# Two transformer blocks with split-precision matmuls, mixed attention and gated feed-forward

A Trainium2 kernel in Tile, and a series of changes to it. Each change is traced through the code, then its result is given.

Activations are kept transposed as eight [128, 512] tiles `x0` to `x7`. Most fp32 matmul operands are split into a high and a low `F32R` tile, and `mm3` issues three products per step into PSUM, while weights stream through `wraw` and the kept weight tiles. Generators added by `self.add` and `self.dense` trace the vector, scalar and Pool work around the matmuls, and `pin` chains every tensor-engine instruction to the one before it, advancing an estimated clock `self.pt`. `bridge` splits the last output tiles of a projection into two 256-column halves, so that the `chain` of each half (norm sums, residual update, `h[k]`) runs beside matmuls. Working tiles come from numbered slots handed out by `W` and from named tags, so a new tile waits until the earlier tile in its slot has been read for the last time.

## The inputs

The reference program's inputs, by name, type and shape:

~~~text
x: float32 [1, 512, 1024]
norm_mix_pre_g: float32 [1, 1024]
w_in: float32 [1, 1024, 5120]
w_branch_a: float32 [1, 512, 1024]
w_branch_b: float32 [1, 512, 1024]
lam_q1: float32 [1, 64]
lam_k1: float32 [1, 64]
lam_q2: float32 [1, 64]
lam_k2: float32 [1, 64]
diff_subln_g: float32 [1, 128]
w_out: float32 [1, 1024, 1024]
norm_mix_post_g: float32 [1, 1024]
norm_ffn_pre_g: float32 [1, 1024]
w_gate: float32 [1, 1024, 2816]
w_up: float32 [1, 1024, 2816]
w_down: float32 [1, 2816, 1024]
norm_ffn_post_g: float32 [1, 1024]
c_2: float32 [1, 1024]
w_ada_2: float32 [1, 1024, 6144]
b_ada_2: float32 [1, 6144]
norm1_g_2: float32 [1, 1024]
w_in_2: float32 [1, 1024, 3088]
gla_w_gate_2: float32 [1, 16, 256]
gla_b_gate_2: float32 [1, 256]
gla_norm_g_2: float32 [1, 128]
q_norm_g_2: float32 [1, 64]
k_norm_g_2: float32 [1, 64]
w_out_2: float32 [1, 1024, 1024]
norm2_g_2: float32 [1, 1024]
w_up_2: float32 [1, 1024, 5632]
conv_w_2: float32 [1, 3, 5632]
conv_b_2: float32 [1, 5632]
w_down_2: float32 [1, 2816, 1024]
~~~

## The kernel

This version passes the check below. Parts that the changes do not touch are left out, as marked.

~~~python
from collections import deque
from contextlib import ExitStack
import numpy as np
import concourse.bass as bass
import concourse.tile as tile
from concourse import mybir
from concourse.masks import make_identity
F32 = mybir.dt.float32
F32R = mybir.dt.float32r
AF = mybir.ActivationFunctionType
ALU = mybir.AluOpType
NOSYNC = mybir.DependencyInfo(mybir.DependencyClass.NoSync, mybir.DependencyReason.DATA)
S = 512
D = 1024
KT = D // 128
TB = S // 128
DFF = 2816
FT = DFF // 128
SCALE = 0.125
LAM_INIT = 0.2
NSLOT = 52
OFF = [0, 128, 384, 768]
PW = 1280
LEVELS = (64, 32, 16, 8, 4, 2, 1)
NTILES = 976 + 784
NCHUNK = -(-NTILES // 8)
VEC_COLS = {}
# ... lines 28 to 35 left out
NVEC = _n
USTR = 0.108
class Done:
    def __init__(self):
        self.at = None
class Task:
    def __init__(self, gen, done=None):
        self.gen, self.ready, self.need, self.acq, self.done = gen, 0.0, None, None, done
class Item:
    def __init__(self, gen, gate=None, done=None):
        self.gen, self.gate, self.done = gen, gate, done
class Emitter:
# ... lines 48 to 61 left out
    def nm(self, s):
        self.uid += 1
        return f"{s}_{self.uid}"
    def t(self, pool, shape, dt, tag, bufs=None):
        kw = {} if bufs is None else {"bufs": bufs}
        return pool.tile(shape, dt, name=self.nm(tag), tag=tag, **kw)
    def phase(self, order=range(NSLOT)):
        self.slot, self.turn, self.free = {}, {}, list(order)
        self.pfree, self.pslot, self.res["prob"] = [0, 1, 2], {}, 3
    def W(self, tag, dt=F32, b=1, shape=(128, 512)):
        n = self.turn[tag] = self.turn.get(tag, -1) + 1
        key = (tag, n % b)
        if key not in self.slot:
            self.slot[key] = self.free.pop(0)
        return self.t(self.work, list(shape), dt, f"w{self.slot[key]}")
    def prob(self):
        i = self.pfree.pop(0)
        p = self.t(self.work, [128, PW], F32, f"p{i}")
        self.pslot[id(p)] = i, p
        return p
    def drop(self, p):
        self.pfree.append(self.pslot.pop(id(p))[0])
        self.res["prob"] += 1
    def vec(self, name, i=0):
        o, _ = VEC_COLS[name]
        return self.vecs[:, o + i:o + i + 1]
    def bank(self, tag="mm"):
        return self.psum.tile([128, 512], F32, name=self.nm(tag), tag=tag,
                              bufs={"mm": 2, "s": 2, "pt": 2, "y": 1, "pc": 1}[tag])
    def sub(self, out, full, hi, eng=None):
        (eng or self.nc.vector).tensor_tensor(out=out, in0=full, in1=hi, op=ALU.subtract)
    def pin(self, i, us):
        if self.prev_pe is not None:
            self.tc.add_manual_dep(i.ins, self.prev_pe.ins.name, NOSYNC, reason="order")
        self.prev_pe = i
        self.pt += us
    def mm(self, out, lhsT, rhs, start, stop):
        n = int(np.prod(rhs.shape[1:]))
        us = max(0.106, 0.216 * n / 512) if rhs.dtype == F32R else max(0.5, 1.14 * n / 512)
        self.pin(self.nc.tensor.matmul(out, lhsT=lhsT, rhs=rhs, start=start, stop=stop), us)
    def tr(self, out, in_):
        self.pin(self.nc.tensor.transpose(out, in_, self.ident), USTR)
    def mm3(self, out, l, r, first=True, last=True):
        self.mm(out, l[0], r[0], first, False)
        self.mm(out, l[0], r[1], False, False)
        self.mm(out, l[1], r[0], False, last)
    def add(self, gen, done=None):
        self.tasks.append(Task(gen, done))
    def dense(self, gen, gate=None):
        d = Done()
        self.fill.append(Item(gen, gate, d))
        return d
# ... lines 114 to 184 left out
    def _raw(self, c):
        if c < NCHUNK and c not in self.raws:
            raw = self.t(self.wp, [128, 1024], F32, "wraw", 2)
            self.nc.sync.dma_start(out=raw, in_=self.a["w"][c])
            self.raws[c] = raw
# ... lines 190 to 215 left out
    def kstep(self, ps, w, m, k, rhs, first, last):
        self.mm3(ps, self.wt((w, k, m)), rhs, first, last)
# ... lines 218 to 232 left out
    def now(self, w, m, rhs, evac, between=None):
        for k, _ in enumerate(self.mtile(None, w, m, rhs, evac)):
            if between is not None:
                between(k)
    def colsum(self, ps, sq, first=True, last=True, c=0, tbs=range(TB)):
        for tb in tbs:
            for i in range(2):
                o = (tb - tbs[0]) * 128
                self.mm(ps[:, 8 * c + 2 * tb:8 * c + 2 * tb + 2], sq[i][:, o:o + 128], self.ones2,
                        first and tb == tbs[0] and i == 0, last and tb == tbs[-1] and i == 1)
    def parts(self, full, dst=None):
        hi, lo = dst or (self.t(self.sm, [128, 512], F32R, t, 1)[:, :full.shape[1]] for t in ("sqh", "sql"))
        self.nc.scalar.copy(hi, full)
        self.sub(lo, full, hi)
        return hi, lo
    def squares(self, x):
        return self.parts(self.square(x))
    def gather(self, acc, sq):
        if acc is None:
            return sq
        self.nc.gpsimd.tensor_tensor(out=acc, in0=acc, in1=sq, op=ALU.add)
        return acc
    def after(self, ins, first):
        self.tc.add_manual_dep(ins.ins, first.ins.name, NOSYNC, reason="order")
    def sums(self, ps, n=1, tbs=range(TB)):
        v = ps[:, :8 * n].rearrange("p (c t u) -> p c t u", c=n, u=2)[:, :, tbs[0]:tbs[-1] + 1, 0]
        return v[:, 0] if n == 1 else v
    def power(self, v):
        n = v.shape[1]
        r = self.t(self.sm, [128, n], F32, "rr")
        self.nc.gpsimd.tensor_tensor(out=r, in0=v, in1=self.mhalf[:, :n], op=ALU.pow)
        return r
    def rstd(self, ss, n, count, eps):
        v = self.t(self.sm, [128, n], F32, "rv")
        self.nc.vector.tensor_scalar(v, ss, 1.0 / count, eps, op0=ALU.mult, op1=ALU.add)
        return self.power(v)
    def bcast(self, r, tag="pt"):
        ps = self.bank(tag)
        for tb in range(r.shape[1]):
            self.tr(ps[:, tb * 128:(tb + 1) * 128], r[:, tb:tb + 1].to_broadcast([128, 128]))
        return ps
    def bcast_sb(self, r, slot=None, tag="pt"):
        ps = self.bcast(r, tag)
        o = self.t(self.sm, [128, 512], F32, "rbc", 1) if slot is None else slot
        self.nc.vector.tensor_copy(o, ps)
        return o
    def square(self, x, sq=None):
        if sq is None:
            sq = self.t(self.sm, [128, 512], F32, "sq", 2)[:, :x.shape[1]]
        self.nc.scalar.activation(sq, x, AF.Square)
        return sq
    def hpair(self, k):
        return [self.t(self.hp, [128, 512], F32R, f"{t}{k}") for t in ("hh", "hl")]
    def split(self, full, dst):
        self.nc.scalar.copy(dst[0], full)
        self.sub(dst[1], full, dst[0])
        return dst
    def scaled_split(self, x, g, dst):
        nc = self.nc
        hh, hl = dst
        nc.scalar.activation(hh, x, AF.Copy, scale=g)
        nc.vector.scalar_tensor_tensor(out=hl, in0=x, scalar=g, in1=hh, op0=ALU.mult, op1=ALU.subtract)
        return hh, hl
    def qk_pair(self, q32, k32):
# ... lines 297 to 311 left out
        return tq, tk, kl
    def v_parts(self, ps, rb=None, dst=None):
        nc = self.nc
        v32 = self.W("v32", F32, 1)
# ... lines 316 to 364 left out
    def av(self, y, j, v, cols, ph, pl):
        qs = slice(128 * j, 512)
        c = slice(128 * j + cols.start, 128 * j + cols.stop)
        self.mm3(y[:, qs], (v[0][:, c], v[1][:, c]), (ph[:, qs], pl[:, qs]), j == 0, j == TB - 1)
# ... lines 369 to 390 left out
    def block1_mix(self):
# ... lines 392 to 409 left out
        if True:
            T = self.W
# ... lines 412 to 425 left out
            def e_v(box):
                def f(ps):
                    box["v"], g = self.v_parts(ps, rbx["b"])
                    self.add(g, box["vd"])
                return f
            def e_gate(m):
                def f(ps):
                    g = (self.t(self.xp, [128, 512], F32, f"x{m}") if m < 8 else T(f"gb{m - 8}"))
                    nc.vector.tensor_tensor(out=g, in0=ps, in1=rbx["b"], op=ALU.mult)
                    gates[m] = g
                return f
            def bias_tile(s):
                b = T("bias", F32, 2)
                nc.gpsimd.tensor_scalar(b, self.dmast, float(s / SCALE), None, op0=ALU.mult)
                return b
# ... lines 441 to 513 left out
            def evacs():
                rbx["b"] = self.bcast_sb(r)
                e_q(box[0], "q")(ps[0])
                box[0]["kd"] = Done()
                box[0]["kd"].at = self.pt + 1.0 + e_q(box[0], "k")(ps[1])
# ... lines 519 to 543 left out
            def over(j):
                ds = att[2 * j:2 * j + 2] if j < 4 else att[4 + j:5 + j]
                return all(d.at is not None for d in ds)
            ng = 0
            def more_gates(n):
                nonlocal ng
                for _ in range(min(n, 16 - ng)):
                    self.dense(self.mtile(None, "w_in", 24 + ng, h, e_gate(ng)))
                    ng += 1
# ... lines 553 to 566 left out
            def e_a(m):
                def f(ps):
                    g = gates[m]
                    nc.scalar.activation(g, g, AF.Sigmoid)
                    nc.vector.tensor_tensor(out=g, in0=g, in1=ps, op=ALU.mult)
                return f
            def e_b(m):
                def f(ps):
                    g, ga = gates[8 + m], gates[m]
                    nc.scalar.activation(g, g, AF.Sigmoid)
                    nc.vector.tensor_tensor(out=g, in0=g, in1=ps, op=ALU.mult)
                    nc.vector.tensor_tensor(out=ga, in0=ga, in1=g, op=ALU.add)
                    mg[m] = self.split(ga, [T(*t) for t in mgt[2 * m:2 * m + 2]])
                return f
            for m in range(8):
                self.dense(self.mtile(None, "w_a", m, ya, e_a(m)),
                           lambda: all(over(j) for j in range(4)) and not any(g is None for g in gates))
            for m in range(8):
                self.dense(self.mtile(None, "w_b", m, yb, e_b(m)), lambda: all(over(j) for j in range(8)))
            self.pump()
        return mg
    def bridge(self, w, rhs, g, slots, evac, chain, cols, h, tags=("mm", "s", "s", "y")):
        n = len(rhs)
        base = len(self.order)
        assert base % 4 == 0 and 8 * n % 4 == 0
        end = (base + 8 * n) // 4
        for i in list(range((base + n * (8 - g)) // 4, end - 4)) + list(range(end, end + 8)):
            self.keep[i] = (slots.pop(0), slots.pop(0))
        whole = slice(0, 512)
        ps = self.kouter([(w, m) for m in range(4)], rhs)
        for m in range(4):
            evac(m, whole, ps[m])
        for m in range(4, 8 - g):
            self.now(w, m, rhs, lambda ps: evac(m, whole, ps))
        kept = {}
        done = [[Done() for _ in range(KT)] for _ in range(2)]
        def half(m, t):
            c = slice(256 * t, 256 * t + 256)
            ps = self.bank()
            for k in range(n):
                if t == 0:
                    kept[m, k] = self.wt((w, k, m))
                self.mm3(ps[:, c], kept[m, k], [r[:, c] for r in rhs[k]], k == 0, k == n - 1)
                yield 0.0
            if m < 7:
                evac(m, c, ps)
            else:
                self.add(chain(t, c, ps, done[t]))
        out = []
        def after():
            for i in range(4):
                out.append(self.bank(tags[i]))
            for t in range(2):
                c = slice(256 * t, 256 * t + 256)
                for k in range(KT):
                    yield done[t][k]
                    for i, (w2, m2) in enumerate(cols):
                        if t == 0:
                            kept[m2, w2, k] = self.wt((w2, k, m2))
                        self.mm3(out[i][:, c], kept[m2, w2, k], [r[:, c] for r in h[k]], k == 0, k == KT - 1)
                    yield 0.0
        for t in range(2):
            for m in range(8 - g, 8):
                self.dense(half(m, t))
        self.dense(after())
        self.pump()
        return out
    def block1_rest(self, mg):
# ... lines 635 to 637 left out
        if True:
            T = self.W
            x = [self.t(self.xp, [128, 512], F32, f"x{k}") for k in range(KT)]
            for k in range(KT):
                nc.gpsimd.dma_start(out=x[k], in_=a["xT"][k])
            fs = [T(f"al{m + 14}") for m in range(8)]
            acc, acc2 = T("ah21"), T("al5")
            sqs = {}
            h = [None] * 8
            def fevac(m, c, ps):
                nc.scalar.activation(fs[m][:, c], ps[:, c], AF.Copy, scale=self.vec("g_mix_post", m))
            def evac(m, c, ps):
                if m not in sqs:
                    sqs[m] = acc if m == 0 else T(f"ah{18 + m % 3}")
                sq = self.square(ps[:, c], sqs[m][:, c])
                fevac(m, c, ps)
                if m:
                    self.gather(acc[:, c], sq)
            def chain(t, c, ps, done):
                tbs = range(2 * t, 2 * t + 2)
                sq = self.square(ps[:, c])
                fevac(7, c, ps)
                nc.vector.tensor_tensor(out=sq, in0=sq, in1=acc[:, c], op=ALU.add)
                sq = self.parts(sq)
                yield 2.0
                pc = self.bank("pc")
                self.colsum(pc, sq, tbs=tbs)
                r = self.rstd(self.sums(pc, 1, tbs), 2, D, 1e-6)
                yield 2.0
                pb = self.bcast(r)[:, :256]
                for k in range(KT):
                    eng = nc.vector if k < 3 else nc.gpsimd
                    f, xk = fs[k][:, c], x[k][:, c]
                    nc.vector.tensor_tensor(out=f, in0=f, in1=pb, op=ALU.mult)
                    eng.tensor_tensor(out=xk, in0=xk, in1=f, op=ALU.add)
                    if t == 0:
                        h[k] = self.hpair(k)
                    self.scaled_split(xk, self.vec("g_ffn_pre", k), [p[:, c] for p in h[k]])
                    if k == 0:
                        self.square(xk, acc2[:, c])
                    else:
                        if t == 0:
                            sqs[8 + k] = T(f"al{2 + k % 3}")
                        self.gather(acc2[:, c], self.square(xk, sqs[8 + k][:, c]))
                    done[k].at = self.pt + 1.8
                    yield 0.8
            slots = [(f"ah{i}", F32R) for i in range(14, 18)]
            slots += [(f"{t}{i}", F32R) for i in range(6, 14) for t in ("ah", "al")]
            ps = self.bridge("w_out", mg, 3, slots, evac, chain,
                             [("w_gate", 0), ("w_up", 0), ("w_gate", 1), ("w_up", 1)], h)
            pc = self.bank("pc")
            self.colsum(pc, self.parts(acc2))
            ssx = self.t(self.sm, [128, 4], F32, "ssx")
            nc.vector.tensor_copy(ssx, self.sums(pc))
            r = self.rstd(ssx, 4, D, 1e-6)
            rbx = {}
            act = []
            def e_gate(box):
                def e(ps):
                    g = T("g", F32, 2)
                    nc.vector.tensor_tensor(out=g, in0=ps, in1=rbx["b"], op=ALU.mult)
                    sg = T("sg", F32, 2)
                    nc.scalar.activation(sg, g, AF.Sigmoid)
                    nc.gpsimd.tensor_tensor(out=g, in0=g, in1=sg, op=ALU.mult)
                    box.append(g)
                return e
# ... lines 704 to 714 left out
            def evacs():
                rbx["b"] = self.bcast_sb(r)
                for m in range(2):
                    box = []
                    e_gate(box)(ps[2 * m])
                    e_up(box)(ps[2 * m + 1])
            box = []
            for k, _ in enumerate(self.mtile(self.bank("pt"), "w_gate", 2, h, e_gate(box))):
                if k == 4:
                    evacs()
            self.now("w_up", 2, h, e_up(box))
            cond = self.t(self.work, [128, PW], F32, "p0")[:, :1024]
            nc.sync.dma_start(out=cond, in_=a["c"])
            sg = self.t(self.work, [128, PW], F32, "p1")[:, :1024]
            nc.scalar.activation(sg, cond, AF.Sigmoid)
            self.after(nc.vector.tensor_tensor(out=cond, in0=cond, in1=sg, op=ALU.mult), self.dve)
            junk = T("junk", mybir.dt.bfloat16, shape=[128, 1024])
            ni = 0
            for m in range(3, FT):
# ... lines 734 to 736 left out
                while ni < min(48, 3 * (m - 2)):
                    wa = self.t(self.work, [128, PW], F32, f"p{1 + ni % 2}")[:, :1024]
                    nc.sync.dma_start(out=wa, in_=a["w_ada"][ni])
                    nc.vector.scalar_tensor_tensor(
                        out=junk, in0=wa, scalar=1.0, in1=cond, op0=ALU.mult, op1=ALU.mult,
                        accum_out=self.mod[:, ni:ni + 1])
                    ni += 1
            o = VEC_COLS["b_ada"][0]
            nc.vector.tensor_tensor(out=self.mod, in0=self.mod, in1=self.vecs[:, o:o + 48], op=ALU.add)
            for i, g in ((0, "g_n1"), (1, "g_n2")):
                o = VEC_COLS[g][0]
                nc.vector.scalar_tensor_tensor(
                    out=self.gm[:, 8 * i:8 * i + 8], in0=self.mod[:, 24 * i + 8:24 * i + 16], scalar=1.0,
                    in1=self.vecs[:, o:o + 8], op0=ALU.add, op1=ALU.mult)
            old = [self.slot[t + str(m), 0] for m in range(FT) for t in ("ah", "al")]
            self.phase([i for i in range(NSLOT) if i not in old] + old)
            fs = [self.t(self.work, [128, PW], F32, f"p{i}") for i in range(3)]
            fs = [t[:, 512 * i:512 * i + 512] for t in fs for i in range(2)]
            fs += [self.t(self.sm, [128, 512], F32, t, 1) for t in ("rbc", "dm")]
            acc = [T("gq0"), T("gq1"), T("gk0")]
            h = [None] * 8
            def evac(m, c, ps):
                sq = self.square(ps, None if m else acc[0])
                nc.scalar.activation(fs[m], ps, AF.Copy, scale=self.vec("g_ffn_post", m))
                g2 = self.gsq[:, m:m + 1]
                if m == 0:
                    nc.vector.tensor_scalar(acc[1], sq, g2, None, op0=ALU.mult)
                    nc.vector.tensor_tensor(out=acc[2], in0=fs[m], in1=x[m], op=ALU.mult)
                else:
                    nc.vector.scalar_tensor_tensor(out=acc[1], in0=sq, scalar=g2, in1=acc[1],
                                                   op0=ALU.mult, op1=ALU.add)
                    self.gather(acc[0], sq)
                    t = T("gk1")
                    nc.vector.tensor_tensor(out=t, in0=fs[m], in1=x[m], op=ALU.mult)
                    self.gather(acc[2], t)
            def chain(t, c, ps, done):
                tbs = range(2 * t, 2 * t + 2)
                sq = self.square(ps[:, c])
                f = fs[7][:, c]
                nc.scalar.activation(f, ps[:, c], AF.Copy, scale=self.vec("g_ffn_post", 7))
                a0, a1, a2 = (v[:, c] for v in acc)
                nc.vector.tensor_tensor(out=a0, in0=a0, in1=sq, op=ALU.add)
                tt = T("gk1")[:, c]
                nc.vector.tensor_tensor(out=tt, in0=f, in1=x[7][:, c], op=ALU.mult)
                nc.vector.scalar_tensor_tensor(out=a1, in0=sq, scalar=self.gsq[:, 7:8], in1=a1,
                                               op0=ALU.mult, op1=ALU.add)
                nc.vector.tensor_tensor(out=a2, in0=a2, in1=tt, op=ALU.add)
                d = [self.t(self.sm, [128, 512], F32R, t, b) for t, b in (("sqh", 1), ("sql", 1), ("sq", 2))]
                d = [(d[0][:, :256], d[1][:, :256]), (d[0][:, 256:], d[1][:, 256:]), (d[2][:, :256], d[2][:, 256:])]
                d = [self.parts(v, p) for v, p in zip((a0, a1, a2), d)]
                yield 4.0
                pc = self.bank("pc")
                for i in range(3):
                    self.colsum(pc, d[i], i == 0, i == 2, i, tbs)
                pv = self.t(self.sm, [128, 3, 2], F32, "pv")
                nc.vector.tensor_copy(pv, self.sums(pc, 3, tbs))
                r = self.rstd(pv[:, 0], 2, D, 1e-6)
                t1 = self.t(self.sm, [128, 2], F32, "t1")
                nc.vector.tensor_tensor(out=t1, in0=pv[:, 1], in1=r, op=ALU.mult)
                nc.vector.scalar_tensor_tensor(out=t1, in0=pv[:, 2], scalar=2.0, in1=t1, op0=ALU.mult,
                                               op1=ALU.add)
                nc.vector.tensor_tensor(out=t1, in0=t1, in1=r, op=ALU.mult)
                nc.vector.tensor_tensor(out=t1, in0=t1, in1=ssx[:, 2 * t:2 * t + 2], op=ALU.add)
                r2 = self.rstd(t1, 2, D, 1e-6)
                yield 2.0
                pb = self.bcast(r)[:, :256]
                def update(k):
                    eng = nc.vector if k < 2 else nc.gpsimd
                    f, xk = fs[k][:, c], x[k][:, c]
                    nc.vector.tensor_tensor(out=f, in0=f, in1=pb, op=ALU.mult)
                    self.pool = eng.tensor_tensor(out=xk, in0=xk, in1=f, op=ALU.add)
                update(0)
                update(1)
                yield 1.0
                pb2 = self.bcast(r2)[:, :256]
                for k in range(KT):
                    if k + 2 < KT:
                        update(k + 2)
                    if t == 0:
                        h[k] = self.hpair(k)
                    self.ada(k, x[k][:, c], pb2, 0, [p[:, c] for p in h[k]], fs[k][:, c])
                    done[k].at = self.pt + 1.8
                    yield 0.8
            slots = [(t, F32R) for t in ("c64", "c128", "c256", "A0")]
            slots += [(t, F32R, 2) for t in ("tq0", "tq1", "tk0", "tk1") for _ in range(2)]
            slots += [(f"{t}{i}", F32R) for i in range(4) for t in ("yah", "yal")]
            ps = self.bridge("w_down", act, 1, slots, evac, chain, [("w_in2", m) for m in range(4)], h)
        return x, h, ps
    def ada(self, k, x, rb, i, dst, t=None):
        nc = self.nc
        if t is None:
            t = self.t(self.sm, [128, 512], F32, "sq", 2)[:, :x.shape[1]]
        nc.vector.tensor_tensor(out=t, in0=x, in1=rb, op=ALU.mult)
        nc.scalar.activation(t, t, AF.Identity, scale=self.gm[:, 8 * i + k:8 * i + k + 1],
                             bias=self.mod[:, 24 * i + k:24 * i + k + 1])
        self.split(t, dst)
    def headsum(self, ps, sq):
        for tb in range(TB):
            for i in range(2):
                self.mm(ps[:, 2 * tb:2 * tb + 2], sq[i][:, tb * 128:(tb + 1) * 128], self.hsel, i == 0, i == 1)
    def block2_mix(self, x, h, ps):
        nc, a, tc = self.nc, self.a, self.tc
        T = self.W
        xd = self.t(self.dp, [8, 128, 512], F32, "xd")
        for k in range(KT):
            nc.sync.dma_start(out=xd[k], in_=x[k])
        if True:
            X = lambda k, dt=F32: self.t(self.xp, [128, 512], dt, f"x{k}")
# ... lines 845 to 856 left out
            def e_g(l, p, sc, w):
                o = T(f"{w}{p}")
                def f(ps):
                    nc.scalar.activation(o, ps, AF.Copy, scale=sc)
                    l[p] = o
                return f
            graw = T("E", F32, 2)[:, :128]
            nc.sync.dma_start(out=graw, in_=a["w2_low"])
            wh, wl = self.split(graw, [T(t, F32R)[:, :128] for t in ("A2", "A3")])
            pg = self.bank("y")
            for k in range(KT):
                c = slice(16 * k, 16 * k + 16)
                self.mm3(pg[:16], (wh[:, c], wl[:, c]), h[k], k == 0, k == KT - 1)
            wga = T("c64")[:16, :256]
            nc.sync.dma_start(out=wga, in_=a["w2_gate"])
            praw = self.prob()
            lraw = praw[:, :896]
            nc.sync.dma_start(out=lraw, in_=a["lmask"])
            lncm = self.t(self.sm, [128, 512], F32, "rbc", 1)
            nc.sync.dma_start(out=lncm, in_=a["lncm"])
            self.dmast = self.t(self.sm, [128, 512], F32, "dm", 1)
            nc.sync.dma_start(out=self.dmast, in_=a["dmast"])
            glr = T("A1")[:16]
            nc.scalar.copy(glr, pg[:16])
            for i, (l, p, sc, w) in enumerate(((gq, 0, 0.125, "gq"), (gq, 1, 0.125, "gq"),
                                               (gk, 0, 1.0, "gk"), (gk, 1, 1.0, "gk"))):
                e_g(l, p, sc, w)(ps[i])
            lmask = T("lmask", mybir.dt.uint8, shape=[128, 7, 128])
            lm = nc.gpsimd.tensor_copy(lmask.rearrange("p a b -> p (a b)"), lraw)
            self.after(lm, self.pool)
            self.res["prob"] -= 1
            self.drop(praw)
            pad = [[T(f"pad{i}{b}", F32R) for i in range(4)] for b in range(2)]
            for b in range(2):
                for t in pad[b]:
                    self.after(nc.gpsimd.memset(t.bitcast(F32), 0.0), self.pool)
            def decay():
                yield 1.0
                es = []
                for p in range(2):
                    ps = self.bank("s")
                    self.mm(ps, wga[:, 128 * p:128 * p + 128], glr, True, True)
                    z = la[p] = X(4 + p)
                    nc.vector.tensor_scalar(z, ps, self.vec("b_gate", p), None, op0=ALU.add)
                    e = T(f"A{2 + p}")
                    nc.vector.scalar_tensor_tensor(out=e, in0=z, scalar=-1.0, in1=z, op0=ALU.mult, op1=ALU.min)
                    es.append(e)
                for e in es:
                    nc.scalar.activation(e, e, AF.Exp)
                for p, e in enumerate(es):
                    nc.scalar.activation(e, e, AF.Ln, bias=self.ones[:, :1])
                    nc.vector.scalar_tensor_tensor(out=la[p], in0=la[p], scalar=0.0, in1=e, op0=ALU.min,
                                                   op1=ALU.subtract)
                    lad[p].at = self.pt + 5.0
            def e_gv(hd):
                def f(ps):
                    dst = (X(2 * hd, F32R), X(2 * hd + 1, F32R)) if hd < 2 else None
                    gv[hd], g = self.v_parts(ps, dst=dst)
                    self.add(g, gvd[hd])
                return f
            def e_gr(j):
                def f(ps):
                    g = X((4, 6, 7, 5)[j])
                    nc.scalar.copy(g, ps)
                    gr[j] = g
                return f
            def silu():
                for d in grd:
                    yield d
                for j in range(4):
                    e = T("E", F32, 2)
                    nc.scalar.activation(e, gr[j], AF.Sigmoid)
                    nc.vector.tensor_tensor(out=gr[j], in0=gr[j], in1=e, op=ALU.mult)
                silud.at = self.pt
            def gla(p):
                yield lad[p]
# ... lines 933 to 935 left out
                for n in (64, 128, 256):
# ... lines 937 to 940 left out
                    cs[n] = c
                scan[p].at = self.pt
                def halves(t, s):
                    return t.rearrange("p (n h s) -> p n h s", h=2, s=s)
                def decayed(s):
# ... lines 946 to 949 left out
                    ref = cv[:, :, 0, s - 1:s].to_broadcast([128, n, s])
                    nc.gpsimd.tensor_tensor(out=ev[:, :, 0], in0=ref, in1=cv[:, :, 0], op=ALU.subtract)
                    if s >= 64:
                        nc.vector.tensor_copy(ev[:, :, 1], cv[:, :, 1])
                    else:
                        nc.gpsimd.tensor_tensor(out=ev[:, :, 1], in0=cv[:, :, 1], in1=ref, op=ALU.subtract)
                    nc.scalar.activation(e, e, AF.Exp, scale=1.0 / 16.0)
                    nc.gpsimd.tensor_tensor(out=ev[:, :, 0], in0=ev[:, :, 0], in1=kv[:, :, 0], op=ALU.mult)
                    nc.vector.tensor_tensor(out=ev[:, :, 1], in0=ev[:, :, 1], in1=qv[:, :, 1], op=ALU.mult)
                    return e
# ... lines 960 to 965 left out
                def near(s, b):
                    e = decayed(s)
                    kh, kl, qh, ql = pad[b]
                    ek, k0, k1 = (halves(t, s)[:, :, 0] for t in (e, kh, kl))
                    nc.scalar.copy(k0, ek)
                    self.sub(k1, ek, k0)
                    for hd in range(2):
# ... lines 973 to 977 left out
                        self.sub(q1, eq, q0)
                    return pad[b]
                def prod(ps, xx, e, kc, pick, first):
                    own = slice(64 * e, 64 * e + 64)
                    self.mm3(ps, [t[own, kc] for t in xx], [pick(t[own]) for t in xx], first, True)
                xx = near(LEVELS[0], 0)
                yield "sq"
                t = T("E", F32, 2)
                nc.gpsimd.tensor_tensor(out=t, in0=q, in1=k, op=ALU.mult)
                t = self.parts(t)
                yield 5.5
                pd = self.bank("pc")
                self.headsum(pd, t)
                self.res["sq"] += 1
                dg = self.t(self.sm, [128, 8], F32, "dg")
                nc.vector.tensor_copy(dg, pd[:, :8])
                A = [T(f"A{2 * p}"), T(f"A{2 * p + 1}")]
# ... lines 995 to 1053 left out
            def gla_norm(hd, o):
# ... lines 1055 to 1067 left out
                ov[hd] = o
            def qk_norm(w, f, box, done):
                yield "sq"
                sq = self.squares(f)
# ... lines 1072 to 1087 left out
                if "q" in box and "k" in box:
                    box["qk"] = self.qk_pair(box["q"], box["k"])
                    yield 5.0
                    done.at = self.pt
            def e_a(w, box, done):
                def f(ps):
                    o = T(f"{w}32")
                    nc.scalar.copy(o, ps)
                    self.add(qk_norm(w, o, box, done))
                return f
            def e_av(box):
                def f(ps):
                    box["v"], g = self.v_parts(ps)
                    self.add(g, box["vd"])
                return f
            def dilated(j, e, box):
# ... lines 1104 to 1106 left out
                nc.vector.scalar_tensor_tensor(
                    out=b, in0=self.dmast, scalar=float(2.0 ** -(2 * j + e + 1) / SCALE), in1=lncm,
                    op0=ALU.mult, op1=ALU.add)
                o = []
# ... lines 1111 to 1119 left out
                yield from self.att_v(p, box["v"], slice(64 * e, 64 * e + 64), y[:64])
                if ya[j] is None:
                    ya[j] = T(f"yah{j}", F32R), T(f"yal{j}", F32R)
                own = slice(64 * e, 64 * e + 64)
# ... lines 1124 to 1129 left out
            def pair(j):
                yield qkd[j]
                for e in range(2):
                    self.add(dilated(j, e, box[j]), att[2 * j + e])
            def dense(m, ev, gate=None):
                return self.dense(self.mtile(None, "w_in2", m, h, ev), gate)
            def made(*ds):
                return lambda: all(d.at is not None for d in ds)
            self.add(decay())
            self.add(gla(0))
# ... lines 1140 to 1143 left out
            def d_gv(i, *g):
                dense(4 + i, e_gv(i), made(*g))
            def d_gr(i, *g):
                grd[i] = dense(8 + i, e_gr(i), made(*g))
            def d_qk(i, *g):
                if i:
                    g += (qkd[i - 1],)
                dense(12 + i, e_a("q", box[i], qkd[i]), made(*g))
                dense(16 + i, e_a("k", box[i], qkd[i]), made(*g))
            def d_v(i, *g):
                dense(20 + i, e_av(box[i]), made(*g))
# ... lines 1155 to 1171 left out
            for hd in range(4):
                yg[hd] = self.split(ov[hd], [T(f"pad{i}{hd % 2}", F32R) for i in (0, 1)] if hd < 2 else
                                    [T(f"pad{i}{hd % 2}", F32R) for i in (2, 3)])
            self.mixed = yg + ya
            x = [self.t(self.xp, [128, 512], F32, f"x{k}") for k in range(KT)]
            for k in range(KT):
                nc.gpsimd.dma_start(out=x[k], in_=xd[k])
        return x
    def block2_rest(self, x):
# ... lines 1181 to 1183 left out
        if True:
            T = self.W
            acc = T("ah21")
            sqs = {}
            h = [None] * 8
            def evac(m, c, ps):
                xm = x[m][:, c]
                nc.vector.scalar_tensor_tensor(out=xm, in0=ps[:, c], scalar=self.mod[:, 16 + m:17 + m], in1=xm,
                                               op0=ALU.mult, op1=ALU.add)
                if m == 7:
                    return self.square(xm)
                if m not in sqs:
                    sqs[m] = acc if m == 0 else T(f"ah{18 + m % 3}")
                sq = self.square(xm, sqs[m][:, c])
                if m:
                    self.gather(acc[:, c], sq)
            def chain(t, c, ps, done):
                tbs = range(2 * t, 2 * t + 2)
                sq = evac(7, c, ps)
                nc.vector.tensor_tensor(out=sq, in0=sq, in1=acc[:, c], op=ALU.add)
                sq = self.parts(sq)
                yield 2.4
                pc = self.bank("pc")
                self.colsum(pc, sq, tbs=tbs)
                r = self.rstd(self.sums(pc, 1, tbs), 2, D, 1e-6)
                yield 2.0
                pb = self.bcast(r)[:, :256]
                for k in range(KT):
                    if t == 0:
                        h[k] = self.hpair(k)
                    self.ada(k, x[k][:, c], pb, 1, [p[:, c] for p in h[k]])
                    done[k].at = self.pt + 1.6
                    yield 0.6
            slots = [(f"ah{i}", F32R) for i in range(14, 18)]
            slots += [(f"{t}{i}", F32R) for i in range(6, 14) for t in ("ah", "al")]
            ps = self.bridge("w_out2", self.mixed, 3, slots, evac, chain,
                             [("w_up2", 0), ("w_up2", FT), ("w_up2", 1), ("w_up2", FT + 1)], h)
            act = []
            def conv(box, c, w):
                def e(ps):
                    u = T(w, F32, 2)
                    nc.scalar.activation(u, ps, AF.Identity, scale=self.vec("cw2", c), bias=self.vec("cb", c))
                    nc.vector.scalar_tensor_tensor(out=u[:, 1:], in0=ps[:, :511], scalar=self.vec("cw1", c),
                                                   in1=u[:, 1:], op0=ALU.mult, op1=ALU.add)
                    nc.vector.scalar_tensor_tensor(out=u[:, 2:], in0=ps[:, :510], scalar=self.vec("cw0", c),
                                                   in1=u[:, 2:], op0=ALU.mult, op1=ALU.add)
                    box.append(u)
                    if len(box) < 2:
                        sg = T("sg", F32, 2)
                        nc.scalar.activation(sg, u, AF.Sigmoid)
                        nc.gpsimd.tensor_tensor(out=u, in0=u, in1=sg, op=ALU.mult)
                        return
                    nc.vector.tensor_tensor(out=u, in0=u, in1=box[0], op=ALU.mult)
# ... lines 1237 to 1242 left out
            for m in range(FT):
                box = []
                for i, c in enumerate((m, FT + m)):
                    e = conv(box, c, ("cg", "cv")[i])
                    if m < 2:
                        e(ps[2 * m + i])
                    else:
                        self.now("w_up2", c, h, e)
            def last(m):
                def e(ps):
                    nc.vector.scalar_tensor_tensor(out=x[m], in0=ps, scalar=self.mod[:, 40 + m:41 + m], in1=x[m],
                                                   op0=ALU.mult, op1=ALU.add)
                    nc.sync.dma_start(out=a["outT"][m], in_=x[m])
                return e
            for m in range(8):
                self.now("w_down2", m, act, last(m))
    def run(self):
        nc, tc, a = self.nc, self.tc, self.a
        with ExitStack() as es:
            pool = lambda n, b=1, **kw: es.enter_context(tc.tile_pool(name=n, bufs=b, **kw))
            self.cp = pool("const")
            self.sm = pool("small", 4)
            self.wp = pool("weights")
            self.xp = pool("x")
            self.dp = pool("spill", space=bass.MemoryType.DRAM)
            self.hp = pool("h")
            self.work = pool("work")
            self.psum = pool("psum", space=bass.MemoryType.PSUM)
            C = lambda shape, tag, dt=F32: self.t(self.cp, shape, dt, tag)
            self.vecs = C([128, NVEC], "vecs")
            self.dmast = self.t(self.sm, [128, 512], F32, "dm", 1)
            self.ident = C([128, 128], "ident")
            make_identity(nc, self.ident)
            self.ones = C([128, 2], "ones")
            nc.vector.memset(self.ones, 1.0)
            self.one256 = C([128, 256], "one256")
            nc.gpsimd.memset(self.one256, 1.0)
            self.ones2 = C([128, 2], "ones2", F32R)
            nc.vector.tensor_copy(self.ones2, self.ones)
            hsel = C([128, 2], "hself")
            nc.vector.memset(hsel, 0.0)
            nc.vector.memset(hsel[0:64, 0:1], 1.0)
            nc.vector.memset(hsel[64:128, 1:2], 1.0)
            self.hsel = C([128, 2], "hsel", F32R)
            nc.vector.tensor_copy(self.hsel, hsel)
            self.mhalf = C([128, 16], "mhalf")
# ... lines 1289 to 1296 left out
    def prepare(self):
        pass
def stream(inp, order):
# ... lines 1300 to 1305 left out
    out = np.zeros((NCHUNK, 128, 8, 128), np.float32)
    for i, (w, k, m) in enumerate(order):
        c, o = divmod(i, 8)
        out[c, :, o] = src[w][128 * k:128 * k + 128, 128 * m:128 * m + 128]
    return out.reshape(NCHUNK, 128, 1024)
def layout(g):
# ... lines 1312 to 1318 left out
    vs += [col(np.tile(g[n][0], 2)) for n in ("q_norm_g_2", "k_norm_g_2")]
# ... lines 1320 to 1327 left out
    d = (np.arange(512)[None, :] - np.arange(128)[:, None] - 384)
    o["dmast"] = np.where(d <= 0, d, -1e30).astype(np.float32)
    t = -d
    cnt = ((t >= 0) & (t <= 128)).astype(int) + ((t >= 0) & (t % 4 == 0)) + ((t >= 0) & (t % 16 == 0))
# ... lines 1332 to 1337 left out
OUTS = {"outT": ((8, 128, 512), F32)}
def program(inputs):
# ... lines 1340 to 1343 left out
    a = {k: nc.dram_tensor(k, v.shape, mybir.dt.from_np(v.dtype), kind="ExternalInput").ap()
         for k, v in arrays.items()}
    a["w"] = nc.dram_tensor("w", (NCHUNK, 128, 1024), F32, kind="ExternalInput").ap()
    for k, (s, d) in OUTS.items():
        a[k] = nc.dram_tensor(k, s, d, kind="ExternalOutput").ap()
# ... lines 1349 to 1353 left out
def kernel(**inputs):
    from concourse.bass_utils import run_bass_kernel_spmd
    nc, arrays = program(inputs)
    r = run_bass_kernel_spmd(nc, [arrays], core_ids=[0])
    y = r.results[0]["outT"].reshape(1024, 512)
    return np.ascontiguousarray(y.T)[None]
~~~

## The check

Each version is built for the chip and then run in the instruction-level simulator with its race detector on. The run must end, and the outputs must be finite and agree with the reference within bounds. A version can fail by a data race (a PSUM bank conflict among them), a semaphore race, a deadlock, NaN or inf, wrong values, a read of memory that it has not written, or a refusal by the build. The simulator fills memory that was never written with NaN and refuses most reads of bytes that still belong to an earlier tile. Tile gives a tile its slot at its first write; tiles of one tag take their slots in the order in which the code first writes them, while other ready work may be reordered; a deadlock over slots is found when the kernel is built.

## Change 1, to the kernel above

~~~diff
--- before.py
+++ after.py
@@ -874,8 +874,6 @@
             nc.sync.dma_start(out=lraw, in_=a["lmask"])
             lncm = self.t(self.sm, [128, 512], F32, "rbc", 1)
             nc.sync.dma_start(out=lncm, in_=a["lncm"])
-            self.dmast = self.t(self.sm, [128, 512], F32, "dm", 1)
-            nc.sync.dma_start(out=self.dmast, in_=a["dmast"])
             glr = T("A1")[:16]
             nc.scalar.copy(glr, pg[:16])
             for i, (l, p, sc, w) in enumerate(((gq, 0, 0.125, "gq"), (gq, 1, 0.125, "gq"),
@@ -887,9 +885,11 @@
             self.res["prob"] -= 1
             self.drop(praw)
             pad = [[T(f"pad{i}{b}", F32R) for i in range(4)] for b in range(2)]
+            zero = T("E", F32, 2)
+            self.after(nc.gpsimd.memset(zero, 0.0), self.pool)
             for b in range(2):
-                for t in pad[b]:
-                    self.after(nc.gpsimd.memset(t.bitcast(F32), 0.0), self.pool)
+                for i, t in enumerate(pad[b]):
+                    nc.gpsimd.tensor_copy(t, zero)
             def decay():
                 yield 1.0
                 es = []
~~~

The reload of `self.dmast` under tag `dm` in `block2_mix` is removed, and the `pad` tiles are zeroed by `tensor_copy` from a `zero` tile in the `E` rotation. Two things are to be checked: whether the tile that `self.dmast` names still owns the `dm` slot when `dilated` reads it, and whether the extra `E` turn leaves every other `E` tile its slot until its last read.

`run` makes `self.dmast` under tag `dm`, which has one slot. In `block1_rest`, `fs += [self.t(self.sm, [128, 512], F32, t, 1) for t in ("rbc", "dm")]` makes `fs[6]` an `rbc` tile and `fs[7]` a second `dm` tile, first written by the `AF.Copy` activation on `f` in `chain`. With the reload gone, `dilated` reads the tile from `run`, as `in0=self.dmast` beside `in1=lncm`. So `fs[7]` needs a slot that is released only after `dilated`.

`lncm` needs the single `rbc` slot, held by `fs[6]` until `update(6)` and `ada` at `k` = 6. Those need `pb`, made from `pv`, which copies all three sums, the third over `a2`. `a2` takes in `tt`, the product of `fs[7]` and `x[7]`. The circle is closed: `fs[7]`, `dm`, `dilated`, `lncm`, `rbc`, `fs[6]`, `a2`, `fs[7]`.

`zero` takes turn 1 of `E` after `graw` at turn 0. Its eight readers wait for no later `E` tile, so that place adds no circle. The kernel stops at `dm`.

Verdict: it deadlocks.

Result: the version deadlocked.

~~~text
DeadlockException: Deadlock detected!
Tile p0_1601_7476 (needed by I-7477, InstDMACopy from kernel.py::874) is waiting for a slot of tag 'p0' of pool 'work' (bufs=1); all of that tag's slots are held by p0_1388_6101.
Tile rbc_1602_7478 (needed by I-7479, InstDMACopy from kernel.py::876) is waiting for a slot of tag 'rbc' of pool 'small' (bufs=1); all of that tag's slots are held by rbc_1391_6104.
Tile dm_1392_6105 (needed by I-6919, InstActivation from kernel.py::776) is waiting for a slot of tag 'dm' of pool 'small' (bufs=1); all of that tag's slots are held by dm_2_79.
Tile wraw_1594_7301 (needed by I-7302, InstDMACopy from kernel.py::188) is waiting for a slot of tag 'wraw' of pool 'weights' (bufs=2); all of that tag's slots are held by wraw_1580_7199, wraw_1589_7255.
[cut]
~~~

## Change 2, to the kernel above

~~~diff
--- before.py
+++ after.py
@@ -750,13 +750,13 @@
                     in1=self.vecs[:, o:o + 8], op0=ALU.add, op1=ALU.mult)
             old = [self.slot[t + str(m), 0] for m in range(FT) for t in ("ah", "al")]
             self.phase([i for i in range(NSLOT) if i not in old] + old)
-            fs = [self.t(self.work, [128, PW], F32, f"p{i}") for i in range(3)]
-            fs = [t[:, 512 * i:512 * i + 512] for t in fs for i in range(2)]
-            fs += [self.t(self.sm, [128, 512], F32, t, 1) for t in ("rbc", "dm")]
-            acc = [T("gq0"), T("gq1"), T("gk0")]
+            low = [self.t(self.hp, [128, 512], F32R, f"hl{k}") for k in range(KT)]
+            fs = [t.bitcast(F32) for t in low]
+            acc = [None, T("gq0"), T("gq1")]
             h = [None] * 8
             def evac(m, c, ps):
-                sq = self.square(ps, None if m else acc[0])
+                sq = self.square(ps, self.t(self.hp, [128, 512], F32, f"hh{m}"))
+                acc[0] = self.gather(acc[0], sq)
                 nc.scalar.activation(fs[m], ps, AF.Copy, scale=self.vec("g_ffn_post", m))
                 g2 = self.gsq[:, m:m + 1]
                 if m == 0:
@@ -765,8 +765,7 @@
                 else:
                     nc.vector.scalar_tensor_tensor(out=acc[1], in0=sq, scalar=g2, in1=acc[1],
                                                    op0=ALU.mult, op1=ALU.add)
-                    self.gather(acc[0], sq)
-                    t = T("gk1")
+                    t = T("gk1" if m % 2 else "gk0")
                     nc.vector.tensor_tensor(out=t, in0=fs[m], in1=x[m], op=ALU.mult)
                     self.gather(acc[2], t)
             def chain(t, c, ps, done):
~~~

The `w_down` outputs `fs` move to the `hl{k}` tags of `self.hp`, the squares move to `hh{m}`, and `acc[0]` becomes the `hh0` tile. Two things are to be checked: whether all accesses to `fs[k]`, in both halves and inside `ada`, can finish before `h[k]` first writes `hl{k}`, and whether `acc[0]` is read for both halves before `hpair(0)` takes `hh0`.

`self.hp` has one buffer per tag, and `fs[k]` is now the `hl{k}` tile. `chain` passes `fs[k][:, c]` to `ada` as its scratch `t`, and `ada` ends in `self.split(t, dst)`. There `nc.scalar.copy(dst[0], full)` is followed by `self.sub(dst[1], full, dst[0])`, where `full` is the old `hl{k}` tile and `dst[1]` is the new one from `hpair(k)`.

That subtract is the first write of the new tile, so it needs the tag's only slot. The old tile keeps the slot until its last reader has finished, and the subtract is itself a reader. One instruction waits for a release that waits for that instruction, at each of the eight `k`. It is a circle of slot ownership alone: `full` and `dst[1]` cover the same columns, and those of the other half are disjoint.

`acc[0]` is the `hh0` tile written by `evac` at `m` = 0. Both chains finish with `a0` in `parts`, before their `colsum`, and need only `w_down` products for it. No such read needs `h`, so `hh0` is released. The kernel stops one instruction later, at `hl0`.

Verdict: it deadlocks.

Result: the version deadlocked.

~~~text
DeadlockException: Deadlock detected!
Tile hl0_1554_7066 (needed by I-7070, InstTensorTensor from kernel.py::92) is waiting for a slot of tag 'hl0' of pool 'h' (bufs=1); all of that tag's slots are held by hl0_1388_6101.
Tile hl1_1556_7074 (needed by I-7078, InstTensorTensor from kernel.py::92) is waiting for a slot of tag 'hl1' of pool 'h' (bufs=1); all of that tag's slots are held by hl1_1389_6102.
Tile hl2_1558_7082 (needed by I-7086, InstTensorTensor from kernel.py::92) is waiting for a slot of tag 'hl2' of pool 'h' (bufs=1); all of that tag's slots are held by hl2_1390_6103.
Tile hl3_1562_7106 (needed by I-7110, InstTensorTensor from kernel.py::92) is waiting for a slot of tag 'hl3' of pool 'h' (bufs=1); all of that tag's slots are held by hl3_1391_6104.
[cut]
~~~

## Change 3, to the kernel above

~~~diff
--- before.py
+++ after.py
@@ -750,13 +750,13 @@
                     in1=self.vecs[:, o:o + 8], op0=ALU.add, op1=ALU.mult)
             old = [self.slot[t + str(m), 0] for m in range(FT) for t in ("ah", "al")]
             self.phase([i for i in range(NSLOT) if i not in old] + old)
-            fs = [self.t(self.work, [128, PW], F32, f"p{i}") for i in range(3)]
-            fs = [t[:, 512 * i:512 * i + 512] for t in fs for i in range(2)]
-            fs += [self.t(self.sm, [128, 512], F32, t, 1) for t in ("rbc", "dm")]
-            acc = [T("gq0"), T("gq1"), T("gk0")]
+            sqs, fs = {}, [None] * 8
+            acc = [None, T("gq0"), T("gq1")]
             h = [None] * 8
             def evac(m, c, ps):
-                sq = self.square(ps, None if m else acc[0])
+                fs[m] = self.t(self.hp, [128, 512], F32R, f"hl{m}").bitcast(F32)
+                sq = self.square(ps, self.t(self.hp, [128, 512], F32, f"hh{m}"))
+                acc[0] = self.gather(acc[0], sq)
                 nc.scalar.activation(fs[m], ps, AF.Copy, scale=self.vec("g_ffn_post", m))
                 g2 = self.gsq[:, m:m + 1]
                 if m == 0:
@@ -765,13 +765,14 @@
                 else:
                     nc.vector.scalar_tensor_tensor(out=acc[1], in0=sq, scalar=g2, in1=acc[1],
                                                    op0=ALU.mult, op1=ALU.add)
-                    self.gather(acc[0], sq)
-                    t = T("gk1")
+                    t = T("gk1" if m % 2 else "gk0")
                     nc.vector.tensor_tensor(out=t, in0=fs[m], in1=x[m], op=ALU.mult)
                     self.gather(acc[2], t)
             def chain(t, c, ps, done):
                 tbs = range(2 * t, 2 * t + 2)
                 sq = self.square(ps[:, c])
+                if t == 0:
+                    fs[7] = self.t(self.hp, [128, 512], F32R, "hl7").bitcast(F32)
                 f = fs[7][:, c]
                 nc.scalar.activation(f, ps[:, c], AF.Copy, scale=self.vec("g_ffn_post", 7))
                 a0, a1, a2 = (v[:, c] for v in acc)
@@ -800,32 +801,26 @@
                 r2 = self.rstd(t1, 2, D, 1e-6)
                 yield 2.0
                 pb = self.bcast(r)[:, :256]
-                def update(k):
+                for k in range(KT):
                     eng = nc.vector if k < 2 else nc.gpsimd
                     f, xk = fs[k][:, c], x[k][:, c]
                     nc.vector.tensor_tensor(out=f, in0=f, in1=pb, op=ALU.mult)
                     self.pool = eng.tensor_tensor(out=xk, in0=xk, in1=f, op=ALU.add)
-                update(0)
-                update(1)
-                yield 1.0
+                yield 1.5
                 pb2 = self.bcast(r2)[:, :256]
                 for k in range(KT):
-                    if k + 2 < KT:
-                        update(k + 2)
                     if t == 0:
                         h[k] = self.hpair(k)
-                    self.ada(k, x[k][:, c], pb2, 0, [p[:, c] for p in h[k]], fs[k][:, c])
-                    done[k].at = self.pt + 1.8
-                    yield 0.8
+                    self.ada(k, x[k][:, c], pb2, 0, [p[:, c] for p in h[k]])
+                    done[k].at = self.pt + 1.5 + 1.0 * k
             slots = [(t, F32R) for t in ("c64", "c128", "c256", "A0")]
             slots += [(t, F32R, 2) for t in ("tq0", "tq1", "tk0", "tk1") for _ in range(2)]
             slots += [(f"{t}{i}", F32R) for i in range(4) for t in ("yah", "yal")]
             ps = self.bridge("w_down", act, 1, slots, evac, chain, [("w_in2", m) for m in range(4)], h)
         return x, h, ps
-    def ada(self, k, x, rb, i, dst, t=None):
+    def ada(self, k, x, rb, i, dst):
         nc = self.nc
-        if t is None:
-            t = self.t(self.sm, [128, 512], F32, "sq", 2)[:, :x.shape[1]]
+        t = self.t(self.sm, [128, 512], F32, "sq", 2)[:, :x.shape[1]]
         nc.vector.tensor_tensor(out=t, in0=x, in1=rb, op=ALU.mult)
         nc.scalar.activation(t, t, AF.Identity, scale=self.gm[:, 8 * i + k:8 * i + k + 1],
                              bias=self.mod[:, 24 * i + k:24 * i + k + 1])
@@ -874,8 +869,6 @@
             nc.sync.dma_start(out=lraw, in_=a["lmask"])
             lncm = self.t(self.sm, [128, 512], F32, "rbc", 1)
             nc.sync.dma_start(out=lncm, in_=a["lncm"])
-            self.dmast = self.t(self.sm, [128, 512], F32, "dm", 1)
-            nc.sync.dma_start(out=self.dmast, in_=a["dmast"])
             glr = T("A1")[:16]
             nc.scalar.copy(glr, pg[:16])
             for i, (l, p, sc, w) in enumerate(((gq, 0, 0.125, "gq"), (gq, 1, 0.125, "gq"),
@@ -887,9 +880,11 @@
             self.res["prob"] -= 1
             self.drop(praw)
             pad = [[T(f"pad{i}{b}", F32R) for i in range(4)] for b in range(2)]
+            zero = T("E", F32, 2)
+            self.after(nc.gpsimd.memset(zero, 0.0), self.pool)
             for b in range(2):
-                for t in pad[b]:
-                    self.after(nc.gpsimd.memset(t.bitcast(F32), 0.0), self.pool)
+                for i, t in enumerate(pad[b]):
+                    nc.gpsimd.tensor_copy(t, zero)
             def decay():
                 yield 1.0
                 es = []
@@ -1212,8 +1207,7 @@
                     if t == 0:
                         h[k] = self.hpair(k)
                     self.ada(k, x[k][:, c], pb, 1, [p[:, c] for p in h[k]])
-                    done[k].at = self.pt + 1.6
-                    yield 0.6
+                    done[k].at = self.pt + 1.5 + 0.9 * k
             slots = [(f"ah{i}", F32R) for i in range(14, 18)]
             slots += [(f"{t}{i}", F32R) for i in range(6, 14) for t in ("ah", "al")]
             ps = self.bridge("w_out2", self.mixed, 3, slots, evac, chain,
@@ -1270,7 +1264,7 @@
             self.psum = pool("psum", space=bass.MemoryType.PSUM)
             C = lambda shape, tag, dt=F32: self.t(self.cp, shape, dt, tag)
             self.vecs = C([128, NVEC], "vecs")
-            self.dmast = self.t(self.sm, [128, 512], F32, "dm", 1)
+            self.dmast = C([128, 512], "dmast")
             self.ident = C([128, 128], "ident")
             make_identity(nc, self.ident)
             self.ones = C([128, 2], "ones")
~~~

`fs` and the squares move into `hl{m}` and `hh{m}`, the update and `ada` loops are separated, `dmast` becomes a constant tile, and the `pad` tiles are zeroed from `zero`. Two things are to be checked: whether `acc[0]` in `hh0` is read for both halves before `hpair(0)` reuses it, and whether the second half's reads of `fs[k]` can finish before `h[k]` must be written.

`evac` at `m` = 0 squares into an `hh0` tile, and `acc[0]` is that tile. `chain` reads `a0` before its `yield 4.0`, columns 0 to 255 in the first half and 256 to 511 in the second, from `w_down` products alone. Neither read needs `h`, so `hh0` is released for `hpair(0)`.

`fs[0]` owns the one `hl0` slot until the second chain's update loop, which needs that chain's `colsum` and `pb`. Count `self.pt` from the first chain's start. `half(7, 1)` costs 22 × 3 × 0.108 = 7.1 µs, so the second `colsum` comes at 11.1 or later and `pb` at 13.1 or later. The first chain reaches `ada` after 7.5 of yields and 1.7 of its own matmuls, and `done[0].at` adds 1.5: 10.7. `after` therefore pins the `k` = 0 `w_in2` matmuls ahead.

Those matmuls wait for `hl0`; its subtract waits for `fs[0]`; `fs[0]` waits for `pb`; `pb` is pinned behind the matmuls. `ada` at `k` = 0 keeps one `sq` slot and the second chain's `d[2]` the other, so `k` = 1 gets none.

Verdict: it deadlocks.

Result: the version deadlocked.

~~~text
DeadlockException: Deadlock detected!
Tile sq_1558_7084 (needed by I-7085, InstTensorTensor from kernel.py::824) is waiting for a slot of tag 'sq' of pool 'small' (bufs=2); all of that tag's slots are held by sq_1547_7061, sq_1555_7077.
Tile hl0_1554_7076 (needed by I-7081, InstTensorTensor from kernel.py::92) is waiting for a slot of tag 'hl0' of pool 'h' (bufs=1); all of that tag's slots are held by hl0_1449_6481.
Tile w14_1753_8134 (needed by I-8135, InstTensorScalarPtr from kernel.py::1102) is waiting for a slot of tag 'w14' of pool 'work' (bufs=1); all of that tag's slots are held by w14_1736_8061.
Tile whi_1646_7567 (needed by I-7569, InstTensorCopy from kernel.py::200) is waiting for a slot of tag 'whi' of pool 'weights' (bufs=4); all of that tag's slots are held by whi_1597_7265, whi_1609_7326, whi_1611_7342, whi_1638_7533.
[cut]
~~~

## Change 4, to the kernel above

~~~diff
--- before.py
+++ after.py
@@ -679,8 +679,7 @@
                         if t == 0:
                             sqs[8 + k] = T(f"al{2 + k % 3}")
                         self.gather(acc2[:, c], self.square(xk, sqs[8 + k][:, c]))
-                    done[k].at = self.pt + 1.8
-                    yield 0.8
+                    done[k].at = self.pt + 1.6 + 1.0 * k
             slots = [(f"ah{i}", F32R) for i in range(14, 18)]
             slots += [(f"{t}{i}", F32R) for i in range(6, 14) for t in ("ah", "al")]
             ps = self.bridge("w_out", mg, 3, slots, evac, chain,
@@ -750,13 +749,13 @@
                     in1=self.vecs[:, o:o + 8], op0=ALU.add, op1=ALU.mult)
             old = [self.slot[t + str(m), 0] for m in range(FT) for t in ("ah", "al")]
             self.phase([i for i in range(NSLOT) if i not in old] + old)
-            fs = [self.t(self.work, [128, PW], F32, f"p{i}") for i in range(3)]
-            fs = [t[:, 512 * i:512 * i + 512] for t in fs for i in range(2)]
-            fs += [self.t(self.sm, [128, 512], F32, t, 1) for t in ("rbc", "dm")]
-            acc = [T("gq0"), T("gq1"), T("gk0")]
+            sqs, fs = {}, [None] * 8
+            acc = [None, T("gq0"), T("gq1")]
             h = [None] * 8
             def evac(m, c, ps):
-                sq = self.square(ps, None if m else acc[0])
+                fs[m] = self.t(self.hp, [128, 512], F32R, f"hl{m}").bitcast(F32)
+                sq = self.square(ps, self.t(self.hp, [128, 512], F32, f"hh{m}"))
+                acc[0] = self.gather(acc[0], sq)
                 nc.scalar.activation(fs[m], ps, AF.Copy, scale=self.vec("g_ffn_post", m))
                 g2 = self.gsq[:, m:m + 1]
                 if m == 0:
@@ -765,13 +764,14 @@
                 else:
                     nc.vector.scalar_tensor_tensor(out=acc[1], in0=sq, scalar=g2, in1=acc[1],
                                                    op0=ALU.mult, op1=ALU.add)
-                    self.gather(acc[0], sq)
-                    t = T("gk1")
+                    t = T("gk1" if m % 2 else "gk0")
                     nc.vector.tensor_tensor(out=t, in0=fs[m], in1=x[m], op=ALU.mult)
                     self.gather(acc[2], t)
             def chain(t, c, ps, done):
                 tbs = range(2 * t, 2 * t + 2)
                 sq = self.square(ps[:, c])
+                if t == 0:
+                    fs[7] = self.t(self.hp, [128, 512], F32R, "hl7").bitcast(F32)
                 f = fs[7][:, c]
                 nc.scalar.activation(f, ps[:, c], AF.Copy, scale=self.vec("g_ffn_post", 7))
                 a0, a1, a2 = (v[:, c] for v in acc)
@@ -800,32 +800,26 @@
                 r2 = self.rstd(t1, 2, D, 1e-6)
                 yield 2.0
                 pb = self.bcast(r)[:, :256]
-                def update(k):
+                for k in range(KT):
                     eng = nc.vector if k < 2 else nc.gpsimd
                     f, xk = fs[k][:, c], x[k][:, c]
                     nc.vector.tensor_tensor(out=f, in0=f, in1=pb, op=ALU.mult)
                     self.pool = eng.tensor_tensor(out=xk, in0=xk, in1=f, op=ALU.add)
-                update(0)
-                update(1)
-                yield 1.0
+                yield 1.5
                 pb2 = self.bcast(r2)[:, :256]
                 for k in range(KT):
-                    if k + 2 < KT:
-                        update(k + 2)
                     if t == 0:
                         h[k] = self.hpair(k)
-                    self.ada(k, x[k][:, c], pb2, 0, [p[:, c] for p in h[k]], fs[k][:, c])
-                    done[k].at = self.pt + 1.8
-                    yield 0.8
+                    self.ada(k, x[k][:, c], pb2, 0, [p[:, c] for p in h[k]])
+                    done[k].at = self.pt + 1.5 + 1.0 * k
             slots = [(t, F32R) for t in ("c64", "c128", "c256", "A0")]
             slots += [(t, F32R, 2) for t in ("tq0", "tq1", "tk0", "tk1") for _ in range(2)]
             slots += [(f"{t}{i}", F32R) for i in range(4) for t in ("yah", "yal")]
             ps = self.bridge("w_down", act, 1, slots, evac, chain, [("w_in2", m) for m in range(4)], h)
         return x, h, ps
-    def ada(self, k, x, rb, i, dst, t=None):
+    def ada(self, k, x, rb, i, dst):
         nc = self.nc
-        if t is None:
-            t = self.t(self.sm, [128, 512], F32, "sq", 2)[:, :x.shape[1]]
+        t = self.t(self.sm, [128, 512], F32, "sq", 2)[:, :x.shape[1]]
         nc.vector.tensor_tensor(out=t, in0=x, in1=rb, op=ALU.mult)
         nc.scalar.activation(t, t, AF.Identity, scale=self.gm[:, 8 * i + k:8 * i + k + 1],
                              bias=self.mod[:, 24 * i + k:24 * i + k + 1])
@@ -874,8 +868,6 @@
             nc.sync.dma_start(out=lraw, in_=a["lmask"])
             lncm = self.t(self.sm, [128, 512], F32, "rbc", 1)
             nc.sync.dma_start(out=lncm, in_=a["lncm"])
-            self.dmast = self.t(self.sm, [128, 512], F32, "dm", 1)
-            nc.sync.dma_start(out=self.dmast, in_=a["dmast"])
             glr = T("A1")[:16]
             nc.scalar.copy(glr, pg[:16])
             for i, (l, p, sc, w) in enumerate(((gq, 0, 0.125, "gq"), (gq, 1, 0.125, "gq"),
@@ -887,9 +879,11 @@
             self.res["prob"] -= 1
             self.drop(praw)
             pad = [[T(f"pad{i}{b}", F32R) for i in range(4)] for b in range(2)]
+            zero = T("E", F32, 2)
+            self.after(nc.gpsimd.memset(zero, 0.0), self.pool)
             for b in range(2):
-                for t in pad[b]:
-                    self.after(nc.gpsimd.memset(t.bitcast(F32), 0.0), self.pool)
+                for i, t in enumerate(pad[b]):
+                    nc.gpsimd.tensor_copy(t, zero)
             def decay():
                 yield 1.0
                 es = []
@@ -1212,8 +1206,7 @@
                     if t == 0:
                         h[k] = self.hpair(k)
                     self.ada(k, x[k][:, c], pb, 1, [p[:, c] for p in h[k]])
-                    done[k].at = self.pt + 1.6
-                    yield 0.6
+                    done[k].at = self.pt + 1.5 + 0.9 * k
             slots = [(f"ah{i}", F32R) for i in range(14, 18)]
             slots += [(f"{t}{i}", F32R) for i in range(6, 14) for t in ("ah", "al")]
             ps = self.bridge("w_out2", self.mixed, 3, slots, evac, chain,
@@ -1270,7 +1263,7 @@
             self.psum = pool("psum", space=bass.MemoryType.PSUM)
             C = lambda shape, tag, dt=F32: self.t(self.cp, shape, dt, tag)
             self.vecs = C([128, NVEC], "vecs")
-            self.dmast = self.t(self.sm, [128, 512], F32, "dm", 1)
+            self.dmast = C([128, 512], "dmast")
             self.ident = C([128, 128], "ident")
             make_identity(nc, self.ident)
             self.ones = C([128, 2], "ones")
~~~

`fs` and the squares move into the `self.hp` tags, `dmast` becomes constant, `zero` fills the `pad` tiles, and all three `chain` functions drop their per-`k` yields. Two things are to be checked: whether the second half's reads of `fs[k]` can finish before `h[k]` must take `hl{k}`, and whether the `sqs` tiles sharing `al2` to `al4` are released without a cycle through the tensor engine.

`hpair(0)` in the first chain asks for a new `hl0` tile while `fs[0]` owns the tag's only slot. `fs[0][:, 256:]` is still to be multiplied by the second chain's own `pb`. On `self.pt`, counted from the first chain's start, that chain starts after the 22 × 3 × 0.108 = 7.1 µs of `half(7, 1)` and waits 4.0 before `colsum` and 2.0 more before `pb`, so 13.1 or later. `done[0].at` falls at 7.5 of yields plus 1.7 of matmuls plus 1.5, which is 10.7.

So the first-half `w_in2` matmuls at `k` = 0 are pinned first. They need `hl0`, its subtract needs `fs[0]` released, that needs `pb`, and `pb` stands behind them: a circle. The scratch of `ada` at `k` = 0 and the second chain's `d[2]` hold both `sq` slots, so `k` = 1 stops as well.

In `block1_rest`, `sqs[12]` waits for the second half of `sqs[9]` in `al3`. `scaled_split` comes before that square, and apart from the gathers `acc2` is read only after `bridge`. No pinned matmul there waits for a square in `al2` to `al4`, so this place holds.

Verdict: it deadlocks.

Result: the version deadlocked.

~~~text
DeadlockException: Deadlock detected!
Tile sq_1558_7084 (needed by I-7085, InstTensorTensor from kernel.py::823) is waiting for a slot of tag 'sq' of pool 'small' (bufs=2); all of that tag's slots are held by sq_1547_7061, sq_1555_7077.
Tile hl0_1554_7076 (needed by I-7081, InstTensorTensor from kernel.py::92) is waiting for a slot of tag 'hl0' of pool 'h' (bufs=1); all of that tag's slots are held by hl0_1449_6481.
Tile w14_1753_8134 (needed by I-8135, InstTensorScalarPtr from kernel.py::1101) is waiting for a slot of tag 'w14' of pool 'work' (bufs=1); all of that tag's slots are held by w14_1736_8061.
Tile whi_1646_7567 (needed by I-7569, InstTensorCopy from kernel.py::200) is waiting for a slot of tag 'whi' of pool 'weights' (bufs=4); all of that tag's slots are held by whi_1597_7265, whi_1609_7326, whi_1611_7342, whi_1638_7533.
[cut]
~~~

## Change 5, to the kernel above

~~~diff
--- before.py
+++ after.py
@@ -679,8 +679,7 @@
                         if t == 0:
                             sqs[8 + k] = T(f"al{2 + k % 3}")
                         self.gather(acc2[:, c], self.square(xk, sqs[8 + k][:, c]))
-                    done[k].at = self.pt + 1.8
-                    yield 0.8
+                    done[k].at = self.pt + 1.6 + 1.0 * k
             slots = [(f"ah{i}", F32R) for i in range(14, 18)]
             slots += [(f"{t}{i}", F32R) for i in range(6, 14) for t in ("ah", "al")]
             ps = self.bridge("w_out", mg, 3, slots, evac, chain,
~~~

The per-`k` yield in the `chain` of `block1_rest` is removed, and `done[k].at` is staggered by `k` instead. Two things are to be checked: whether the `sqs[8 + k]` tiles sharing `al2` to `al4` across both halves are released without a cycle of waits through the pinned matmul order, and whether `after()` reads each half of `h[k]` only once `scaled_split` has written it.

`T(f"al{2 + k % 3}")` gives `k` = 1, 4, 7 the tag `al3`, `k` = 2, 5 `al4` and `k` = 3, 6 `al2`, each with one slot. `sqs[9]` is used by both halves, so the first chain's square at `k` = 4 waits for the second chain's gather at `k` = 1. That gather needs the second `pb`, whose transposes may be pinned behind first-half matmuls. Those matmuls read `h[k]`, which `scaled_split` writes from `xk` before the square is traced. Apart from the gathers, `acc2` is read only by `self.colsum(pc, self.parts(acc2))`, after `bridge` returns, and its two halves are disjoint columns. No matmul in the bridge waits for a square in these `al` tiles, so every `al` slot is released in turn.

`Done` starts with `at` as `None`. `done[k].at` is set after `scaled_split` has been traced for that half, and `after` yields `done[t][k]` before its twelve matmuls on `r[:, c]`. Each read is thus traced after its write and carries the tracked dependency. The offset `1.6 + 1.0 * k` moves only the matmuls' place in the order.

Verdict: it passes the check.

Result: the version passed the check.

## Change 6, to the kernel above

~~~diff
--- before.py
+++ after.py
@@ -887,9 +887,11 @@
             self.res["prob"] -= 1
             self.drop(praw)
             pad = [[T(f"pad{i}{b}", F32R) for i in range(4)] for b in range(2)]
+            zero = T("E", F32, 2)
+            self.after(nc.gpsimd.memset(zero, 0.0), self.pool)
             for b in range(2):
-                for t in pad[b]:
-                    self.after(nc.gpsimd.memset(t.bitcast(F32), 0.0), self.pool)
+                for i, t in enumerate(pad[b]):
+                    nc.gpsimd.tensor_copy(t, zero)
             def decay():
                 yield 1.0
                 es = []
~~~

The `pad` tiles are zeroed by `tensor_copy` from one memset `zero` tile in the `E` rotation, in place of a memset each. Two things are to be checked: whether every `pad` tile is wholly zero before `near` writes into it, and whether the extra `E` turn, with its earlier claim from `self.free`, leaves every later tag a slot whose previous tile can be released.

`pad` holds eight tiles of 128 × 512, and `zero` has the same shape. The loops over `b` and `i` copy the whole of `zero` into each one, in place of the whole-tile memsets. The copies read what the memset wrote, so they follow it and, through it, `self.pool`. All are traced while `block2_mix` is being set up, before `self.add(gla(0))`, so the writes in `near` come later on the same tiles and are ordered after the zeroing. Every element of every `pad` tile is zero by then.

`E` rotates over two slots: `graw` is turn 0, and `zero` is now turn 1. The next `E` tile waits for `graw`, which `split` reads, and the one after waits for `zero`, which eight Pool copies read. From then on each waits for the one two before it.

`gla` and `silu` take several `E` turns, so slot ("E", 1) is claimed in any case and the count of 52 suffices. By now `gq0` to `gk1` and four kept weight tiles (`c64`, `c128`, `c256`, `A0`) have used the eight slots outside `old`. Those still in `self.free` last held `act` tiles, which the `w_down` matmuls release.

Verdict: it passes the check.

Result: the version passed the check.
